# A change to a kernel

A Trainium2 kernel in raw Bass. Each change is traced through the code before it is run; then its result is given, and at the end why.

## The inputs

From the reference program:

~~~python
D_MODEL = 2048
BATCH = 1
SEQ = 256
DEPTH = 1
N_META = 16
BLOCK = 128
PAD = BLOCK - N_META
EPS = 1e-6
NEG = -1e30
FOX_HEADS = 8
FOX_HEAD_DIM = D_MODEL // 16
FOX_WIDTH = FOX_HEADS * FOX_HEAD_DIM
CONV_CH = D_MODEL // 2
CONV_K = 3
GLA_HEADS = 4
GLA_DK = D_MODEL // 16
GLA_DV = D_MODEL // 8
GLA_RANK = 16
GLA_TAU = 16.0
D_FF = D_MODEL * 11 // 4
MLP_CONV_K = 3
SPLIT_SIZES = (FOX_WIDTH, FOX_WIDTH, FOX_WIDTH, FOX_HEADS,
               CONV_CH, CONV_CH, CONV_CH,
               GLA_HEADS * GLA_DK, GLA_HEADS * GLA_DK, GLA_HEADS * GLA_DV, GLA_HEADS * GLA_DV, GLA_RANK,
               D_MODEL, D_MODEL, D_MODEL)
N_IN = sum(SPLIT_SIZES)
SPLIT_POINTS = tuple(sum(SPLIT_SIZES[:i + 1]) for i in range(len(SPLIT_SIZES) - 1))
FOX_F_START = 3 * FOX_WIDTH
kernel_name = 'hybrid_fox_shortconv_gla_block'
_drawn_inputs = setup_inputs
def setup_inputs(seed: int = 0) -> dict:
    key = jax.random.key(seed)
    ks = jax.random.split(key, 20)
    def nrm(k, shape, scale):
        return jax.random.normal(k, shape, jnp.float32) * scale
    w_in = nrm(ks[3], (DEPTH, D_MODEL, N_IN), D_MODEL ** -0.5)
    w_in = w_in.at[:, :, FOX_F_START:FOX_F_START + FOX_HEADS].multiply(0.1)
    return {
        'x': nrm(ks[0], (BATCH, SEQ, D_MODEL), 1.0),
        'meta_tokens': nrm(ks[1], (N_META, D_MODEL), 1.0),
        'norm1_g': 1.0 + nrm(ks[2], (DEPTH, D_MODEL), 0.1),
        'w_in': w_in,
        'fox_b_f': 3.0 + nrm(ks[4], (DEPTH, FOX_HEADS), 0.1),
        'gate_b': nrm(ks[5], (DEPTH, 3 * D_MODEL), 0.01),
        'conv_w': nrm(ks[6], (DEPTH, CONV_K, CONV_CH), CONV_K ** -0.5),
        'gla_w_g2': nrm(ks[7], (DEPTH, GLA_RANK, GLA_HEADS * GLA_DK), GLA_RANK ** -0.5),
        'gla_b_g': nrm(ks[8], (DEPTH, GLA_HEADS * GLA_DK), 0.1),
        'gla_norm_g': 1.0 + nrm(ks[9], (DEPTH, GLA_HEADS * GLA_DV), 0.1),
        'w_a_o': nrm(ks[10], (DEPTH, FOX_WIDTH, D_MODEL), FOX_WIDTH ** -0.5),
        'w_b_o': nrm(ks[11], (DEPTH, CONV_CH, D_MODEL), CONV_CH ** -0.5),
        'w_c_o': nrm(ks[12], (DEPTH, GLA_HEADS * GLA_DV, D_MODEL), (GLA_HEADS * GLA_DV) ** -0.5),
        'w_o': nrm(ks[13], (DEPTH, D_MODEL, D_MODEL), D_MODEL ** -0.5),
        'norm2_g': 1.0 + nrm(ks[14], (DEPTH, D_MODEL), 0.1),
        'w_up': nrm(ks[15], (DEPTH, D_MODEL, 2 * D_FF), D_MODEL ** -0.5),
        'mlp_conv_w': nrm(ks[16], (DEPTH, MLP_CONV_K, 2 * D_FF), MLP_CONV_K ** -0.5),
        'w_down': nrm(ks[17], (DEPTH, D_FF, D_MODEL), D_FF ** -0.5),
        'final_norm_g': 1.0 + nrm(ks[18], (D_MODEL,), 0.1),
    }
def setup_inputs(seed=0):
    import zlib
    import numpy as np
    out = dict(_drawn_inputs(seed))
    spreads = {}
    factors = {'fox_b_f': 50.656, 'gate_b': 24.155, 'gla_b_g': 4.522}
    for name, (base, spread) in spreads.items():
        noise = np.random.default_rng([zlib.crc32(name.encode()), seed]).standard_normal(out[name].shape)
        drawn = base * np.exp(spread * noise) if base else spread * noise
        out[name] = __import__('jax').numpy.asarray(drawn.astype(out[name].dtype))
    for name, factor in factors.items():
        out[name] = (out[name] * factor).astype(out[name].dtype)
    return out
~~~

## The kernel

This version passes the check below. Parts that the changes do not touch are left out, as marked.

~~~python
from contextlib import ExitStack
import concourse.bass as bass
from concourse import mybir
ALU = mybir.AluOpType
ACT = mybir.ActivationFunctionType
F32 = mybir.dt.float32
F32R = mybir.dt.float32r
AX_X = mybir.AxisListType.X
P = 128
EPS = 1e-6
NEG = -1e30
SLOTS = 4
# ... lines 13 to 41 left out
def hybrid_layer(nc, x, meta_tokens, norm1_g, w_in, fox_b_f, gate_b, conv_w, gla_w_g2, gla_b_g,
                 gla_norm_g, w_a_o, w_b_o, w_c_o, w_o, norm2_g, w_up, mlp_conv_w, w_down,
                 final_norm_g, out):
    _, SEQ, D = x.shape
    META = meta_tokens.shape[0]
    T = META + SEQ
# ... lines 48 to 52 left out
    GH = GK // P
    GV = w_c_o.shape[1]
# ... lines 55 to 70 left out
    DV = GV // GH
    assert META == 4 * SB and SEQ == 2 * P and FW == CH == GV == 8 * P and DV == 2 * P and CONV_K == 3
# ... lines 73 to 91 left out
    BLK = 32
    VTOK_DMAS = (P // BLK) * (1 + P // BLK)
    GV_DMAS = VTOK_DMAS
    PT_DMAS = (P // BLK) * (2 + P // BLK)
    DK = KJ * COLS // DCOLS
    DQ = FT // DK
    BR_SET, BR_PER = (0, 0), (4, 4)
# ... lines 99 to 101 left out
    GT_SET = tuple(BR_SET[s] + BR.trips * BR_PER[s] for s in range(2))
# ... lines 103 to 105 left out
    with ExitStack() as ctx:
        def sem(name):
            return ctx.enter_context(nc.semaphore(name))
# ... lines 109 to 111 left out
        ps = ctx.enter_context(nc.psum_tensor("ps", [P, 8, 512], F32))
        AUX = [ps[:, 4 + b, :] for b in range(4)]
# ... lines 114 to 169 left out
        blockd = sb("blockd", [P, T], F32, brt)
        every = sb("every", [P, P + SB], F32, brt)
        lmask = sb("lmask", [P, NA + NB], F32, brt)
        fv = sb("fv", [P, 2, T], F32, brt)
# ... lines 174 to 177 left out
        gvm = spare[:, 5 * P:5 * P + 3 * BLK].rearrange("p (g x) -> p g x", x=BLK)
# ... lines 179 to 182 left out
        fvm = sb("fvm", [P, 2, BLK], F32, brt)
# ... lines 184 to 186 left out
        sch = sb("sch", [BLK, 2, BLK], F32, brt)
# ... lines 188 to 192 left out
        eb = sb("eb", [P, T], F32, gates)
# ... lines 194 to 200 left out
        gvt = gvk[:, 0:4, :].rearrange("p g v -> p (g v)").rearrange("p (c v) -> p c v", c=2)
        gvt0 = gvk0[:, 0:2, :].rearrange("p g v -> p (g v)")
        kdtok, kdtok0 = gvk[:, 4, :], gvk0[:, 2, :]
        state = sb("state", [P, 2, DV], F32, brt)
        cc, ch = fv[:, :, 0:NC], fk[:, :, 0:NC]
        gr = gv[:, :, 0:NQ]
        fvb = gv[:].rearrange("p h t -> p (h t)")[:, 0:2 * SEQ].rearrange("p (h t) -> p h t", h=2)
# ... lines 208 to 216 left out
        att = sc[:, 0, 0:T]
        ptm = sb("ptm", [P, 2, 2, BLK], F32, late)
# ... lines 219 to 243 left out
        H2T_DMAS = 2 * (P // BLK) ** 2
# ... lines 245 to 253 left out
        set_free = [sem("set0_free"), sem("set1_free")]
        vec = sem("vec")
        x_in = [sem(f"x_in{c}") for c in range(4)]
        xa_in, xa_ps, xa_copied, wg2_in = sem("xa_in"), sem("xa_ps"), sem("xa_copied"), sem("wg2_in")
        g1_in, g1_ps, g1_ok = sem("g1_in"), sem("g1_ps"), sem("g1_ok")
        narrow_in, narrow_ok = sem("narrow_in"), sem("narrow_ok")
        par_in = sem("par_in")
        small_in = sem("small_in")
        sp_turn = sem("sp_turn")
        const_set, mask_step = sem("const_set"), sem("mask_step")
        narrow_zero = sem("narrow_zero")
        par_t, par_ok = sem("par_t"), sem("par_ok")
        xt_ps, xt_copied, xt_odd_copied, x_squared = sem("xt_ps"), sem("xt_copied"), sem("xt_odd_copied"), sem("x_squared")
        warm_set, pads_zero = sem("warm_set"), sem("pads_zero")
        msum_ps, stat_inv, stat_root, diag_ready, rs1_ps, rs1_ready = (
            sem(n) for n in ("msum_ps", "stat_inv", "stat_root", "diag_ready", "rs1_ps", "rs1_ready"))
        sel_ready = sem("sel_ready")
        xg_hi, xg_lo = sem("xg_hi"), sem("xg_lo")
        narrow_ps, nrw_ready, f_abs = sem("narrow_ps"), sem("nrw_ready"), sem("f_abs")
        z_ps, z_abs, z_min, z_exp, z_log, f_log = (sem(n) for n in ("z_ps", "z_abs", "z_min", "z_exp", "z_log", "f_log"))
        gate_ready = sem("gate_ready")
        b_ready = sem("b_ready")
        c_ready, ctok_ps, ctok_copied = sem("c_ready"), sem("ctok_ps"), sem("ctok_copied")
        bh_ready, eb_ready = sem("bh_ready"), sem("eb_ready")
        tri_sub, off_sub, tri_exp, off_exp = sem("tri_sub"), sem("off_sub"), sem("tri_exp"), sem("off_exp")
        off_abs, off_masked = sem("off_abs"), sem("off_masked")
        kd_ready, off_ready, tri_ready, qe_ready = sem("kd_ready"), sem("off_ready"), sem("tri_ready"), sem("qe_ready")
        gvb_ready, gvt_in = sem("gvb_ready"), sem("gvt_in")
        off_ps, tri_ps, st0_ps, st1_ps = sem("off_ps"), sem("tri_ps"), sem("st0_ps"), sem("st1_ps")
        st0_ready, st1_ready, att_ready, go_ps, go_copied = (sem(n) for n in ("st0_ready", "st1_ready", "att_ready", "go_ps", "go_copied"))
        gsq_sum = sem("gsq_sum")
        gstat_ps, gstat_inv, gstat_root = sem("gstat_ps"), sem("gstat_inv"), sem("gstat_root")
        crow_out, crep_in, cmask_step, cmask_ready, fvb_ready, vtok_in, score_ps = sem("crow_out"), sem("crep_in"), sem("cmask_step"), sem("cmask_ready"), sem("fvb_ready"), sem("vtok_in"), sem("score_ps")
        smax_ready, p_exp, p_ready, ptb_ready, pt_in, pv_ps = (sem(n) for n in ("smax_ready", "p_exp", "p_ready", "ptb_ready", "pt_in", "pv_ps"))
        r_silu, oc_full, oc_hi, oa_hi, oa_lo, ob_full, ob_hi, bo_lo = (sem(n) for n in ("r_silu", "oc_full", "oc_hi", "oa_hi", "oa_lo", "ob_full", "ob_hi", "bo_lo"))
        mix_full, mix_hi, mix_lo = sem("mix_full"), sem("mix_hi"), sem("mix_lo")
        h2_hi, h2_lo, h2_squared, h2sq_sum = (sem(n) for n in ("h2_hi", "h2_lo", "h2_squared", "h2sq_sum"))
        r2_ps, r2_step, r2_inv, r2_root = sem("r2_ps"), sem("r2_step"), sem("r2_inv"), sem("r2_root")
        gate_conv, gate_silu, act_full, act_hi, act_lo = (sem(n) for n in ("gate_conv", "gate_silu", "act_full", "act_hi_ok", "act_lo_ok"))
        gf_in, h2b_ready, h2t_in, y_squared, y_gained = (sem(n) for n in ("gf_in", "h2b_ready", "h2t_in", "y_squared", "y_gained"))
        fst_inv, fst_root, fst_ready, y_scaled, y_scaled_act, y_out = (
            sem(n) for n in ("fst_inv", "fst_root", "fst_ready", "y_scaled", "y_scaled_act", "y_out"))
        last_ps, last_sum, last_squared, most_ps, most_sum = (sem(n) for n in ("last_ps", "last_sum", "last_squared", "most_ps", "most_sum"))
        def panel(buf, s):
            return buf[:, s, :].rearrange("p (j n) -> p j n", j=KJ)
        def wide(buf, s):
            return buf[:, s, :].rearrange("p (j n) -> p j n", n=DCOLS)
        def part(ph, i, q, buf):
            at = DPAD + ph.slot(q) * KJ * COLS - (DAT if ph is DN and i * DN.n + q >= SLOTS else 0)
            return buf[:, at:at + KJ * COLS]
        def streamed(i, q, buf):
            return part(DN, i, q, buf).rearrange("p (j n) -> p j n", n=DCOLS)
        def store(eng, g, b):
            eng.dma_start(out[0, b * P:(b + 1) * P, g * DCOLS:(g + 1) * DCOLS], ybuf[:, g, b, :]).then_inc(y_out, 16)
        def tiles(buf, s, j, n):
# ... lines 309 to 324 left out
        def _(sp):
# ... lines 326 to 378 left out
            for i in range(DN.trips):
                for q in range(DN.n):
# ... lines 381 to 387 left out
                    if i == 0 and q == SLOTS:
                        sp.wait_ge(set_free[1], DN_SET[1])
# ... lines 390 to 395 left out
        def _(pool):
# ... lines 397 to 407 left out
            masks = [(blocks(blockd[:, 0:META], 1, SB), META // SB, SB, SB),
                     (blocks(blockd[:, META:T], 2, SB), P // SB, SB, SB)]
# ... lines 410 to 446 left out
            pool.wait_ge(ctok_copied, 1)
            for i in range(BR.trips):
# ... lines 449 to 457 left out
                for vb in range(P // BLK):
                    own = slice(vb * BLK, (vb + 1) * BLK)
                    nc.gpsimd.dma_start(gvk0[0:META, :, own], gvm[vb * BLK:vb * BLK + META, :, :]).then_inc(gvt_in, 16)
                    for tb in range(P // BLK):
                        rows = slice(tb * BLK, (tb + 1) * BLK)
                        nc.gpsimd.dma_start(gvk[rows, :, own], gvb[own, :, rows]).then_inc(gvt_in, 16)
                pool.wait_ge(fvb_ready, i + 1)
                if i > 0:
                    pool.wait_ge(pv_ps, i)
                for fb in range(P // BLK):
                    own = slice(fb * BLK, (fb + 1) * BLK)
                    nc.gpsimd.dma_start(vtok0[0:META, :, own], fvm[fb * BLK:fb * BLK + META, :, :]).then_inc(vtok_in, 16)
                    for tb in range(P // BLK):
                        nc.gpsimd.dma_start(vtok[tb * BLK:(tb + 1) * BLK, :, own],
                                            fvb[own].rearrange("p h (c t) -> p (h c) t", c=2)[:, :, tb * BLK:(tb + 1) * BLK]
                                            ).then_inc(vtok_in, 16)
                pool.wait_ge(crep_in, 32 * (i + 1))
                pool.wait_ge(st1_ready, i + 1)
                parts = ((P, 0, T, ctok[:, 1, :]), (P, T, META + P, ctok[:, 0, :]), (QM, T + META + P, META, ctok0[:]))
                for h in range(2):
                    for rows, at, keys, own in parts:
                        ins = nc.gpsimd.tensor_scalar(cmask[0:rows, h, at:at + keys], crep[0:rows, h, 0:keys], -1.0,
                                                      own[0:rows, 2 * i + h:2 * i + h + 1], ALU.mult, ALU.add)
# ... lines 481 to 490 left out
                for qb in range(P // BLK):
                    rows, at = slice(qb * BLK, (qb + 1) * BLK), QM + qb * BLK
                    for c in range(2):
                        nc.gpsimd.dma_start(pt0[0:META, :, at + c * P:at + c * P + BLK],
                                            ptm[qb * BLK:qb * BLK + META, :, c, :]).then_inc(pt_in, 16)
                    for kb in range(P // BLK):
                        keys = slice(kb * BLK, (kb + 1) * BLK)
                        nc.gpsimd.dma_start(six[0][keys, :, rows], six[1][rows, :, keys]).then_inc(pt_in, 16)
            for g in range(NG):
                pool.wait_ge(h2b_ready, 4 * g + 4)
                for b in range(2):
                    for fb in range(P // BLK):
                        for tb in range(P // BLK):
                            at = b * P + tb * BLK
                            rows = ybuf[tb * BLK:(tb + 1) * BLK, g, b, :].rearrange("p (n f) -> p n f", f=P)
                            nc.gpsimd.dma_start(rows[:, :, fb * BLK:(fb + 1) * BLK],
                                                h2b[fb * BLK:(fb + 1) * BLK, :, at:at + BLK]).then_inc(h2t_in, 16)
# ... lines 508 to 513 left out
        def _(act):
# ... lines 515 to 577 left out
                    act.wait_ge(z_abs, 1)
                    nc.scalar.activation(lall[:], lall[:], ACT.Exp, scale=-1.0).then_inc(z_exp, 1)
                if q == 9:
                    act.wait_ge(z_exp, 1)
                    nc.scalar.activation(flog[:], flog[:], ACT.Ln, bias=ones[0:FH, 0:1]).then_inc(f_log, 1)
                    nc.scalar.activation(lall[:], lall[:], ACT.Ln, bias=ones[:, 0:1]).then_inc(z_log, 1)
            def mixers(i, q):
                if q == 0:
                    act.wait_ge(b_ready, i + 1)
                    nc.scalar.activation(bh[:], ball[:, bass.ds(i, 1), :].rearrange("p a t -> p (a t)"),
                                         ACT.Copy, scale=1.0 / 16).then_inc(bh_ready, 1)
                    act.wait_ge(bh_ready, i + 1)
                    nc.scalar.activation(eb[:], bh[:], ACT.Exp).then_inc(eb_ready, 1)
                if q == 3:
                    act.wait_ge(tri_sub, i + 1)
                    nc.scalar.activation(tri[:], tri[:], ACT.Exp).then_inc(tri_exp, 1)
                if q == 4:
                    act.wait_ge(off_sub, i + 1)
                    nc.scalar.activation(qk[:, :, META:T], qk[:, :, META:T], ACT.Abs)
                    nc.scalar.activation(qk[:, LV - 2:LV, 0:META], qk[:, LV - 2:LV, 0:META], ACT.Abs).then_inc(off_abs, 1)
                    nc.scalar.activation(kd[:], kd[:], ACT.Exp, scale=-1.0)
                    act.wait_ge(off_abs, i + 1)
                    nc.scalar.activation(qk[:, :, META:T], qk[:, :, META:T], ACT.Exp, scale=-1.0)
                    nc.scalar.activation(qk[:, LV - 2:LV, 0:META], qk[:, LV - 2:LV, 0:META], ACT.Exp, scale=-1.0).then_inc(off_exp, 1)
# ... lines 602 to 608 stand in the diff
                        ins = nc.scalar.activation(on[:, e, :], AUX[1 + 2 * e][:, Q0:T], ACT.Copy,
                                                   scale=par[:, bass.ds(i * 2 + (GN + e), 1)])
                    ins.then_inc(go_copied, 1)
                if q == 21:
                    act.wait_ge(gstat_inv, i + 1)
                    nc.scalar.activation(rstd[:, 0:NQ], rinv[:, 0:NQ], ACT.Sqrt).then_inc(gstat_root, 1)
                if i == 0 and q == 5:
                    act.wait_ge(ctok_ps, 1)
                    nc.scalar.copy(ctok[:].rearrange("p b h -> p (b h)"), AUX[3][:, 0:2 * FH])
                    nc.scalar.copy(ctok0[:], AUX[3][0:QM, 2 * FH:3 * FH]).then_inc(ctok_copied, 1)
                if q in (22, 23):
                    h = q - 22
                    act.wait_ge(smax_ready, i * 2 + (h + 1))
                    for part, rows, t in attention_parts(h):
                        ins = nc.scalar.activation(part, part, ACT.Exp,
                                                   bias=nmax[0:rows, h, t:t + 1], accum_out=psum_row[0:rows, h, t:t + 1])
                    ins.then_inc(p_exp, 1)
                if q == 25:
                    act.wait_ge(set_free[1], i * BR_PER[1] + (BR_SET[1] + 4))
                    nc.scalar.activation(sil[:], gr, ACT.Silu).then_inc(r_silu, 1)
                if q == 28:
                    act.wait_ge(oc_full, i + 1)
# ... lines 631 to 649 left out
            def gate_trip(i, first):
                for q in range(GT.n):
# ... lines 652 to 656 left out
                    if q in (3, 7, 11):
                        g = q // 4
                        act.wait_ge(set_free[g % 2], i * 3 + (GT_SET[g % 2] + (1 + g // 2)))
# ... lines 660 to 669 left out
            with act.Fori(0, WO.trips) as i:
                for q in range(WO.n):
                    round_panel(WO, i, q + LOOK)
                    if q % 4 == 3:
                        pair = q // 4
                        act.wait_ge(set_free[pair], i + (WO_SET[pair] + 1))
# ... lines 676 to 696 left out
            def down_trip(i):
                for q in range(DN.n):
# ... lines 699 to 703 left out
                    if q % DQ == DQ - 1 and g < NG - 1:
                        for b in range(2):
                            act.wait_ge(set_free[g % 2], DN_SET[g % 2] + 2 * (g // 2) + b + 1)
# ... lines 707 to 736 left out
        def _(dve):
            chain = [0, 0, 0]
            def link(ins):
                chain[2] += 1
                ins.then_inc(vec, 1)
# ... lines 742 to 759 left out
            def root_step(i, n):
                link(nc.vector.tensor_tensor(newt[:, 0:n], rstd[:, 0:n], rstd[:, 0:n], ALU.mult))
                linked(i)
                link(nc.vector.scalar_tensor_tensor(out=newt[:, 0:n], in0=newt[:, 0:n], scalar=-0.5, in1=var[:, 0:n],
                                                    op0=ALU.mult, op1=ALU.mult))
                linked(i)
                link(nc.vector.scalar_tensor_tensor(out=rstd[:, 0:n], in0=newt[:, 0:n], scalar=1.5, in1=rstd[:, 0:n],
                                                    op0=ALU.add, op1=ALU.mult))
                linked(i)
            def evacuate(dst, ph, i, q, st, n, a=0):
# ... lines 770 to 772 left out
                nc.vector.tensor_tensor(dst, acc, r, ALU.mult).then_inc(set_free[st], 1)
# ... lines 774 to 777 left out
            nc.vector.tensor_reduce(fsel[:], ident[:].rearrange("p (j r) -> p r j", r=NWC)[:, 0:FH, :], AX_X, ALU.add).then_inc(sel_ready, 1)
            nc.vector.tensor_reduce(msel[:], ident[:].rearrange("p (c m) -> p m c", m=META), AX_X, ALU.add).then_inc(sel_ready, 1)
# ... lines 780 to 782 left out
            link(nc.vector.memset(every[:], 0.0))
            linked(0)
            link(nc.vector.memset(subs(every[:])[:, :, 0:1], 1.0))
# ... lines 786 to 796 left out
            for c in range(4):
# ... lines 798 to 803 left out
                if c == 1:
                    dve.wait_ge(msum_ps, 1)
                    link(nc.vector.tensor_copy(sst[0:META, 3, 2:3], ps[0:META, 3, 0:1]))
            def first_branch(q):
                if q == 2:
                    linked(0)
                    dve.wait_ge(x_squared, 3)
                    link(nc.vector.tensor_scalar(sst[:, 0, 0:2], ssq[:, 0:2], 1.0 / D, EPS, ALU.mult, ALU.add))
                    link(nc.vector.tensor_scalar(sst[:, 0, 2:3], sst[:, 3, 2:3], 1.0 / D, EPS, ALU.mult, ALU.add))
                    linked(0)
                    nc.vector.reciprocal(sst[:, 1, :], sst[:, 0, :]).then_inc(stat_inv, 1)
                if q == 3:
                    dve.wait_ge(stat_root, 1)
                    link(nc.vector.tensor_tensor(sst[:, 4, :], sst[:, 2, :], sst[:, 2, :], ALU.mult))
                    linked(0)
                    link(nc.vector.scalar_tensor_tensor(out=sst[:, 4, :], in0=sst[:, 4, :], scalar=-0.5, in1=sst[:, 0, :],
                                                        op0=ALU.mult, op1=ALU.mult))
                    linked(0)
                    link(nc.vector.scalar_tensor_tensor(out=sst[:, 2, :], in0=sst[:, 4, :], scalar=1.5, in1=sst[:, 2, :],
                                                        op0=ALU.add, op1=ALU.mult))
# ... lines 824 to 835 left out
                if q == 6:
                    dve.wait_ge(z_ps, 2)
                    dve.wait_ge(small_in, 16)
                    for n in range(2):
                        nc.vector.tensor_scalar(fmin[:, n * FS:(n + 1) * FS], ZB[n][0:FH, T:T + FS], bf[:, 0:1], 0.0, ALU.add, ALU.min)
                    for g in range(GH):
                        dve.wait_ge(z_ps, g + 1)
                        ins = nc.vector.tensor_scalar(zall[:, g, :], ZB[g][:, 0:T], par[:, BG + g:BG + g + 1], 0.0, ALU.add, ALU.min)
                    ins.then_inc(z_min, 1)
                if q == 10:
                    dve.wait_ge(z_min, 1)
                    dve.wait_ge(f_log, 1)
                    nc.vector.tensor_tensor_scan(crow, fmin[:], flog[:], 0.0, ALU.add, ALU.subtract).then_inc(c_ready, 1)
                    dve.wait_ge(z_log, 1)
                    for g in range(GH):
                        for a, b in ((0, META), (META, META + P), (META + P, T)):
                            ins = nc.vector.tensor_tensor_scan(ball[:, g, a:b], zall[:, g, a:b], lall[:, g, a:b], 0.0, ALU.add, ALU.subtract)
# ... lines 853 to 857 left out
            def mixers(i, q):
# ... lines 859 to 877 left out
                if q == 5:
                    dve.wait_ge(set_free[0], i * BR_PER[0] + (BR_SET[0] + 2))
                    dve.wait_ge(off_exp, i + 1)
                    nc.vector.tensor_tensor(kd[:], kd[:], gqk[:, 1, 0:META + P], ALU.mult).then_inc(kd_ready, 1)
                    for n, level in enumerate(LEVELS):
                        a = 0 if 2 * level <= META else META
                        first, second = halves(qk[:, n, a:T], level)
                        nc.vector.tensor_tensor(first, first, halves(gqk[:, 1, a:T], level)[0], ALU.mult)
                        ins = nc.vector.tensor_tensor(second, second, halves(gqk[:, 0, a:T], level)[1], ALU.mult)
                    ins.then_inc(off_ready, 1)
                    dve.wait_ge(eb_ready, i + 1)
                    nc.vector.tensor_tensor(qe[:], gqk[:, 0, :], eb[:], ALU.mult).then_inc(qe_ready, 1)
                if q in (6, 7, 8):
                    if q == 6:
                        dve.wait_ge(tri_exp, i + 1)
                    for r in ((0,), (1,), (2, 3))[q - 6]:
                        ins = nc.vector.tensor_tensor(tri_r(r), tri_r(r), k16[:, :, r:r + 1].broadcast_to([P, NSB, SB - r]), ALU.mult)
                    if q == 8:
                        link(ins)
                if q in (9, 10, 11):
                    if q == 9:
                        linked(0)
                    for r in ((0,), (1,), (2, 3))[q - 9]:
# ... lines 901 to 912 stand in the diff
                            own = lprod[:, LEVEL_AT[n]:LEVEL_AT[n] + P].rearrange("p (c i t) -> p c i t", c=2, t=level)
                            link(nc.vector.tensor_tensor(second, second, own, ALU.add))
# ... lines 915 to 937 stand in the diff
                    dve.wait_ge(gstat_ps, i + 1)
                    link(nc.vector.tensor_scalar(var[:, 0:NQ], AUX[0][:, 0:NQ], 1.0 / DV, EPS, ALU.mult, ALU.add))
                    linked(0)
                    nc.vector.reciprocal(rinv[:, 0:NQ], var[:, 0:NQ]).then_inc(gstat_inv, 1)
                if q == 23:
                    dve.wait_ge(gstat_root, i + 1)
                    root_step(0, NQ)
                    dve.wait_ge(go_copied, i + 1)
                    link(nc.vector.tensor_tensor(on, on, rstd[:, 0:NQ].unsqueeze(1).broadcast_to([P, 2, NQ]), ALU.mult))
                if q in (21, 22):
                    h = q - 21
                    S = AUX[1 + 2 * h]
                    dve.wait_ge(score_ps, i * 2 + (h + 1))
                    dve.wait_ge(cmask_ready, i + 1)
                    nc.vector.tensor_tensor(sc[:, h, 0:T + META + P], S[:, 0:T + META + P], cmask[:, h, 0:T + META + P], ALU.add)
                    link(nc.vector.tensor_tensor(sch[0:QM, h, 0:META], S[0:QM, T + META + P:432],
                                                 cmask[0:QM, h, T + META + P:432], ALU.add))
                    linked(0)
                    for part, rows, t in attention_parts(h):
                        ins = nc.vector.tensor_reduce(nmax[0:rows, h, t:t + 1], part, AX_X, ALU.max, negate=True)
                    ins.then_inc(smax_ready, 1)
                if q == 24:
                    for h in range(2):
                        dve.wait_ge(p_exp, i * 2 + (h + 1))
                        link(nc.vector.reciprocal(pinv[:, h, :], psum_row[:, h, :]))
# ... lines 963 to 967 left out
                if q == 24:
                    dve.wait_ge(p_ready, i * 2 + 2)
                    for h in range(2):
                        nc.vector.transpose(out=ptb[:, h, 0:P], in_=sc[:, h, T + META:T + META + P])
                        nc.vector.transpose(out=ptb[:, h, P:3 * P], in_=sc[:, h, META:T])
                        nc.vector.transpose(out=ptm[:, h, 0, :], in_=sc[:, h, T:T + BLK])
                        nc.vector.transpose(out=ptm[:, h, 1, :], in_=sc[:, h, 0:BLK])
                        ins = nc.vector.transpose(out=pt0[0:BLK, h, 0:BLK], in_=sch[:, h, :])
# ... lines 976 to 990 left out
                if q == 3:
                    pair_done(BR, i, q + SCQ)
                    nc.vector.tensor_tensor(gqk[:, 1, :], ps[:, 1, 0:T], rs1[:], ALU.mult)
                    nc.vector.scalar_tensor_tensor(out=gqk[:, 0, Q0:T], in0=ps[:, 0, Q0:T], scalar=float(P) ** -0.5, in1=rs1[:, Q0:T],
                                                   op0=ALU.mult, op1=ALU.mult).then_inc(set_free[0], 1)
                if q == 19:
                    pair_done(BR, i, q + SCQ)
                    nc.vector.scalar_tensor_tensor(out=fq[:, :, Q0:T], in0=pset(0, NC)[:, :, QW:], scalar=float(P) ** -0.5,
                                                   in1=rs1[:, Q0:T].unsqueeze(1).broadcast_to([P, 2, NQ]),
                                                   op0=ALU.mult, op1=ALU.mult).then_inc(set_free[0], 1)
                if q in (7, 11, 15, 23):
                    if q == 15:
                        dve.wait_ge(gvt_in, (i + 1) * GV_DMAS * 16)
                    if q == 23:
                        dve.wait_ge(vtok_in, (i + 1) * VTOK_DMAS * 16)
                    dst, a, n = {7: (gv[:], 0, T), 11: (fv[:], 0, T), 15: (fk[:], 0, T), 23: (gr, Q0, NQ)}[q]
                    evacuate(dst, BR, i, q + SCQ, (q // 4) % 2, n, a)
                if q == 7:
                    dve.wait_ge(set_free[1], i * BR_PER[1] + (BR_SET[1] + 2))
                    dve.wait_ge(kd_ready, i + 1)
                    for e in range(2):
                        for c in range(2):
                            nc.vector.transpose(out=gvb[:, 2 * c + e, :], in_=gv[:, e, META + c * P:META + (c + 1) * P])
                        nc.vector.transpose(out=gvm[:, e, :], in_=gv[:, e, 0:BLK])
                    nc.vector.transpose(out=gvb[:, 4, :], in_=kd[:, META:META + P])
                    nc.vector.transpose(out=gvm[:, 2, :], in_=kd[:, 0:BLK]).then_inc(gvb_ready, 1)
            def conv_branch(i, q):
# ... lines 1018 to 1021 left out
                if q == 8:
                    dve.wait_ge(set_free[1], i * BR_PER[1] + (BR_SET[1] + 1))
                    dve.wait_ge(set_free[0], i * BR_PER[0] + (BR_SET[0] + 1))
                    link(nc.vector.tensor_tensor(cc, cc, ch, ALU.mult))
                if q == 9:
                    linked(0)
                    for k in range(CONV_K):
                        for n in range(2):
# ... lines 1030 to 1032 left out
                            else:
                                ins = nc.vector.scalar_tensor_tensor(out=cy[:, n, :], in0=cc[:, n, k:k + NQ], scalar=tap,
                                                                     in1=cy[:, n, :], op0=ALU.mult, op1=ALU.add)
                        link(ins)
                        linked(0)
                if q == 10:
                    link(nc.vector.tensor_tensor(cy, cy, rs1[:, Q0:T].unsqueeze(1).broadcast_to([P, 2, NQ]), ALU.mult))
# ... lines 1040 to 1059 left out
            def gate_trip(i, first):
                if not first:
                    trip(1)
                for q in range(GT.n):
# ... lines 1064 to 1069 left out
                    if q == 13:
                        dve.wait_ge(gate_ready, i * 3 + 1)
                        pair_done(GT, i, q)
                        nc.vector.tensor_tensor(mixf[:], pset(1, NC)[:, :, QW:], gate[:, 0], ALU.mult).then_inc(set_free[1], 1)
                    if q == 15:
                        dve.wait_ge(gate_ready, i * 3 + 2)
                        dve.wait_ge(set_free[1], i * 3 + (GT_SET[1] + 2))
                        pair_done(GT, i, q)
                        nc.vector.tensor_tensor(mixt[:], pset(0, NC)[:, :, QW:], gate[:, 1], ALU.mult).then_inc(set_free[0], 1)
                        dve.wait_ge(gate_ready, i * 3 + 3)
                        dve.wait_ge(set_free[0], i * 3 + (GT_SET[0] + 3))
                        link(nc.vector.tensor_tensor(mixf[:], mixf[:], mixt[:], ALU.add))
                        linked(0 if first else i)
                    if q == 17:
# ... lines 1084 to 1087 left out
                        nc.vector.tensor_tensor(mixt[:], pset(1, NC)[:, :, QW:], gate[:, 2], ALU.mult).then_inc(set_free[1], 1)
                        dve.wait_ge(set_free[1], i * 3 + (GT_SET[1] + 3))
                        nc.vector.tensor_tensor(mixf[:], mixf[:], mixt[:], ALU.add).then_inc(mix_full, 1)
# ... lines 1091 to 1098 left out
            link(nc.vector.memset(sqsum[:], 0.0))
            linked(0)
            straight_done()
            with dve.Fori(0, WO.trips) as i:
                for q in range(WO.n):
                    split_panel(WO, i, q + LOOK)
                    if q % 4 == 3:
# ... lines 1106 to 1108 left out
                        nc.vector.tensor_tensor(hT[:, at, Q0:T], hT[:, at, Q0:T], pset(pair, NC)[:, :, QW:], ALU.add).then_inc(set_free[pair], 1)
                        dve.wait_ge(h2_squared, i * 2 + (pair + 1))
                        for n in range(2):
                            nc.vector.tensor_tensor(sqsum[:, 0:NQ], sqsum[:, 0:NQ], osqm[:, n, :], ALU.add).then_inc(h2sq_sum, 1)
# ... lines 1113 to 1120 left out
            def up_trip(i, first, group=None):
                trip(5)
                for q in range(UP.n):
                    if group is not None and q < 4:
                        if group == 0:
                            dve.wait_ge(set_free[0], UP_SET[0])
                            dve.wait_ge(set_free[1], UP_SET[1])
# ... lines 1128 to 1131 left out
                    if first and q == 1:
                        dve.wait_ge(r2_ps, 1)
                        nc.vector.tensor_scalar(var[:, 0:NQ], AUX[0][:, 0:NQ], 1.0 / D, EPS, ALU.mult, ALU.add).then_inc(r2_step, 1)
                        dve.wait_ge(r2_step, 1)
                        nc.vector.reciprocal(rinv[:, 0:NQ], var[:, 0:NQ]).then_inc(r2_inv, 1)
                    if first and q == 2:
# ... lines 1138 to 1143 left out
                        nc.vector.scalar_tensor_tensor(out=rstd[:, 0:NQ], in0=newt[:, 0:NQ], scalar=1.5, in1=rstd[:, 0:NQ],
                                                       op0=ALU.add, op1=ALU.mult).then_inc(r2_step, 1)
                        dve.wait_ge(r2_step, 4)
                    if q % 4 == 3:
# ... lines 1148 to 1150 left out
                        nc.vector.tensor_tensor(uu[:], pset(half, NC)[:, :, QW:], rstd[:, 0:NQ].unsqueeze(1).broadcast_to([P, 2, NQ]),
                                                ALU.mult).then_inc(set_free[half], 1)
                        dve.wait_ge(set_free[half], i + (UP_SET[half] + 1))
                        for k in range(CONV_K):
                            for n in range(2):
# ... lines 1156 to 1158 left out
                                else:
                                    ins = nc.vector.scalar_tensor_tensor(out=y[:, n, :], in0=uu[:, n, k:k + SEQ], scalar=tap,
                                                                         in1=y[:, n, :], op0=ALU.mult, op1=ALU.add)
                            if k == CONV_K - 1 and not half:
                                ins.then_inc(gate_conv, 1)
                            else:
                                link(ins)
# ... lines 1166 to 1178 left out
            def down_trip(i):
                for q in range(DN.n):
                    if not (i == DN.trips - 1 and q + LOOK >= DN.n):
                        split_panel(DN, i, q + LOOK)
                    if q % DQ == DQ - 1:
# ... lines 1184 to 1188 left out
                        for b in range(2):
                            nc.vector.tensor_tensor(ybuf[:, g, b, :], ybuf[:, g, b, :], ps[:, 2 * (g % 2) + b, :],
                                                    ALU.add).then_inc(set_free[g % 2], 1)
            for i in range(DN.trips):
                down_trip(i)
            def add_last(b, part):
# ... lines 1195 to 1198 left out
                nc.vector.tensor_tensor(own, own, acc, ALU.add).then_inc(last_sum, 1)
            def add_most():
                dve.wait_ge(most_ps, 1)
                own = ybuf[:, NG - 1, 1, :]
                nc.vector.tensor_tensor(own, own, ps[:, 2 * ((NG - 1) % 2) + 1, :], ALU.add).then_inc(most_sum, 1)
                dve.wait_ge(most_sum, 1)
            def mean_last(b, part, into):
                dve.wait_ge(last_squared, b + part + 1)
                link(nc.vector.scalar_tensor_tensor(out=into, in0=ysq[:, b, NG - 1 + part:NG + part], scalar=-4.0 / D,
                                                    in1=ysum[:, 1, b:b + 1], op0=ALU.mult, op1=ALU.add))
# ... lines 1209 to 1212 left out
            def refine_last(b):
                root = tokst[:, 2, b:b + 1]
                dve.wait_ge(fst_root, b + 1)
                link(nc.vector.scalar_tensor_tensor(out=tokst[:, 3, b:b + 1], in0=root, scalar=tokst[:, 0, b:b + 1],
                                                    in1=root, op0=ALU.mult, op1=ALU.mult))
                linked(0)
                nc.vector.scalar_tensor_tensor(out=root, in0=tokst[:, 3, b:b + 1], scalar=3.0, in1=root,
                                               op0=ALU.add, op1=ALU.mult).then_inc(fst_ready, 1)
# ... lines 1221 to 1228 left out
            link(nc.vector.tensor_reduce(ysum[:, 0, :], ysq[:, :, 0:NG - 1], AX_X, ALU.add))
            linked(0)
            link(nc.vector.tensor_scalar(ysum[:, 1, :], ysum[:, 0, :], -4.0 / D, -4.0 * EPS, ALU.mult, ALU.add))
# ... lines 1232 to 1249 left out
        def _(pe):
# ... lines 1251 to 1297 left out
            def first_branch(q):
# ... lines 1299 to 1306 left out
                    nc.tensor.transpose(AUX[0][:, 0:NPAR], prow[0:NPAR, 0, :], ident[0:NPAR, 0:NPAR])
                    nc.tensor.transpose(AUX[0][:, NPAR:NPAR + NCV], prow[0:NCV, 1, :], ident[0:NCV, 0:NCV])
                    for k in range(CONV_K):
                        at = NPAR + NCV + k * 2 * FT
                        ins = nc.tensor.transpose(AUX[0][:, at:at + 2 * FT], prow[0:2 * FT, 2 + k, :], ident[0:2 * FT, 0:2 * FT])
                    ins.then_inc(par_t, 1)
                if q == 5:
                    pe.wait_ge(diag_ready, 1)
                    nc.tensor.matmul(AUX[3][:, 0:T], ones[:], diag[:], start=True, stop=True).then_inc(rs1_ps, 1)
                if q == 5:
                    pe.wait_ge(narrow_ok, 1)
                    for k in range(KT // 4):
                        for j in range(4):
                            ins = nc.tensor.matmul(AUX[1][NWC * j:NWC * (j + 1), 0:T], nws[:, 4 * j + k, :], hT[:, 4 * j + k, :],
                                                   start=k == 0, stop=k == KT // 4 - 1, tile_position=(0, NWC * j))
                    ins.then_inc(narrow_ps, 1)
                if q == 6:
                    pe.wait_ge(nrw_ready, 1)
                    pe.wait_ge(wg2_in, 64)
                    pe.wait_ge(rs1_ready, 1)
                    pe.wait_ge(set_free[0], 1)
                    for n in range(2):
                        nc.tensor.matmul(ZB[n][0:FH, T:T + FS], fsel[:], nrw[:, n * FS:(n + 1) * FS], start=True, stop=True)
# ... lines 1330 to 1336 stand in the diff
                        for c in range(2):
                            tok = slice(META + c * P, META + (c + 1) * P)
                            if level == 32:
                                moving, w = qk[:, n, tok], P
                            else:
                                moving, w = halves(qk[:, n, tok], level)[1], P // 2
                            nc.tensor.matmul(out_[:, at + c * w:at + (c + 1) * w], qk[:, n, tok], moving, start=True, stop=True)
                    for n in range(2):
                        at = META_AT - NA + n * META
# ... lines 1346 to 1362 stand in the diff
                pe.wait_ge(qe_ready, i + 1)
                for e in range(2):
                    o = AUX[1 + 2 * e]
                    cols = slice(e * P, (e + 1) * P)
                    ins = nc.tensor.matmul(o[:, 0:META], gvt0[:, cols], att[:, 0:META], start=True, stop=True)
                    for c in range(2):
                        tok = slice(META + c * P, META + (c + 1) * P)
                        nc.tensor.matmul(o[:, tok], gvt[:, c, cols], att[:, tok], start=True, stop=False)
                        ins = nc.tensor.matmul(o[:, tok], state[:, c, cols], qe[:, tok], start=False, stop=True)
                ins.then_inc(go_ps, 1)
            def fox_scores(i):
                pe.wait_ge(set_free[0], i * BR_PER[0] + (BR_SET[0] + 4))
                pe.wait_ge(set_free[1], i * BR_PER[1] + (BR_SET[1] + 3))
                pe.wait_ge(go_copied, i + 1)
                for h in range(2):
                    S = AUX[1 + 2 * h]
                    nc.tensor.matmul(S[:, 0:T], fq[:, h, META + P:T], fk[:, h, 0:T], start=True, stop=True)
                    nc.tensor.matmul(S[:, T:T + META + P], fq[:, h, META:META + P], fk[:, h, 0:META + P], start=True, stop=True)
                    nc.tensor.matmul(S[0:QM, T + META + P:432], fq[:, h, Q0:META], fk[:, h, 0:META], start=True,
                                     stop=True).then_inc(score_ps, 1)
            def fox_rows():
                pe.wait_ge(c_ready, 1)
                pe.wait_ge(z_abs, 1)
                pe.wait_ge(z_min, 1)
                for c in range(2):
                    nc.tensor.transpose(AUX[3][:, c * FH:(c + 1) * FH], crow[:, META + c * P:META + (c + 1) * P], ident[0:FH, 0:FH])
                nc.tensor.transpose(AUX[3][0:QM, 2 * FH:3 * FH], crow[:, Q0:META], ident[0:FH, 0:FH]).then_inc(ctok_ps, 1)
            def fox_output(i):
                pe.wait_ge(pt_in, (i + 1) * PT_DMAS * 16)
                pe.wait_ge(vtok_in, (i + 1) * VTOK_DMAS * 16)
                for h in range(2):
                    o = AUX[1 + 2 * h]
                    nc.tensor.matmul(o[:, Q0:T], vtok0[:, h, :], pt0[:, h, :], start=True, stop=False)
                    nc.tensor.matmul(o[:, META:T], vtok[:, 2 * h, :], pt[:, h, 0:2 * P], start=False, stop=False)
                    ins = nc.tensor.matmul(o[:, META + P:T], vtok[:, 2 * h + 1, :], pt[:, h, 2 * P:3 * P], start=False, stop=True)
# ... lines 1398 to 1404 stand in the diff
                    nc.tensor.matmul(AUX[0][:, 0:NQ], ones[:], osq[:, 0, :], start=True, stop=True).then_inc(gstat_ps, 1)
                    fox_scores(i)
                if q == 34:
                    fox_output(i)
                if i == 0 and q == 4:
                    fox_rows()
            window = [(C0, NC)] * 3 + [(0, T)] * 4 + [(C0, NC)] * 2
            for i in range(BR.trips):
                for q in range(BR.n):
                    pair = q // 4
                    st = (0, 1, 2, 0, 1, 0, 1, 0, 1)[pair]
                    before = (0, 0, 0, 1, 1, 2, 2, 3, 3)[pair]
                    if q % 4 == 0 and pair != 2 and i + before > 0:
                        pe.wait_ge(set_free[st], i * BR_PER[st] + (BR_SET[st] + before))
                    if i == 0 and pair == 0:
                        pe.wait_ge(xg_lo, 2 * (q + 1))
                    if i == 0 and q == 8:
                        pe.wait_ge(par_ok, 1)
                    if i == 0 and q == 12:
                        pe.wait_ge(z_abs, 1)
                        pe.wait_ge(z_min, 1)
                    if i > 0 and q == 8:
# ... lines 1427 to 1436 left out
            def gate_trip(i, first):
                for q in range(GT.n):
# ... lines 1439 to 1448 left out
                    if kq == 0:
                        pe.wait_ge(set_free[st], i * 3 + (GT_SET[st] + before))
# ... lines 1451 to 1459 left out
            with pe.Fori(0, WO.trips) as i:
                for q in range(WO.n):
                    st, kq = q // 4, q % 4
                    if kq == 0:
                        pe.wait_ge(set_free[st], i + WO_SET[st])
# ... lines 1465 to 1467 left out
            def up_trip(i, first):
                for q in range(UP.n):
                    st, kq = q // 4, q % 4
                    if kq == 0:
                        pe.wait_ge(set_free[st], i + UP_SET[st])
# ... lines 1473 to 1502 left out
            def down_trip(i):
                for q in range(DN.n - SLOTS if i == DN.trips - 1 else DN.n):
                    g, kq = 2 * i + q // DQ, q % DQ
                    st = g % 2
                    if kq == 0:
                        pe.wait_ge(set_free[st], DN_SET[st] + 2 * (g // 2))
# ... lines 1509 to 1542 left out
~~~

## The check

Each version is built for the chip and then run in the instruction-level simulator with its race detector on. The run must end, and the outputs must be finite and agree with the reference within bounds. A version can fail by a data race, a semaphore race, a deadlock, NaN or inf, wrong values, a read of memory that it has not written, or a refusal by the build. The simulator fills memory that was never written with NaN and refuses most reads of bytes that still belong to an earlier tile.

## Change 1, to the kernel above

~~~diff
--- before.py
+++ after.py
@@ -602,7 +602,7 @@
                 if q == 15:
                     act.wait_ge(st0_ps, i + 1)
                     nc.scalar.copy(state[:, 0, :], AUX[3][:, 0:DV]).then_inc(st0_ready, 1)
-                if q == 17:
+                if q == 18:
                     act.wait_ge(go_ps, i + 1)
                     nc.scalar.activation(osq[:], ps[:, 5:8:2, Q0:T], ACT.Square)
                     for e in range(2):
@@ -901,12 +901,24 @@
                         ins = nc.vector.tensor_tensor(tri_r(r), tri_r(r), q16[:, :, r:SB], ALU.mult)
                     if q == 11:
                         ins.then_inc(tri_ready, 1)
-                if q == 10:
+                if q == 12:
+                    dve.wait_ge(set_free[0], i * BR_PER[0] + (BR_SET[0] + 3))
+                    for h in range(2):
+                        nc.vector.transpose(out=fvm[:, h, :], in_=fv[:, h, 0:BLK])
+                        ins = nc.vector.transpose(out=fvb[:, h, :], in_=fv[:, h, META:T])
+                    ins.then_inc(fvb_ready, 1)
+                if q == 15:
                     dve.wait_ge(off_ps, i + 1)
                     nc.vector.tensor_tensor(lprod[:, 0:NA], AUX[1][:, 0:NA], lmask[:, 0:NA], ALU.mult)
                     nc.vector.tensor_tensor(lprod[:, NA:NA + NB], AUX[2][:, 0:NB], lmask[:, NA:NA + NB], ALU.mult).then_inc(off_masked, 1)
-                if q == 11:
+                    dve.wait_ge(st0_ready, i + 1)
+                    dve.wait_ge(st1_ps, i + 1)
+                    nc.vector.scalar_tensor_tensor(out=state[:, 1, :], in0=state[:, 0, :], scalar=eb[:, META + P - 1:META + P],
+                                                   in1=AUX[3][:, DV:2 * DV], op0=ALU.mult, op1=ALU.add).then_inc(st1_ready, 1)
+                if q == 16:
                     dve.wait_ge(off_masked, i + 1)
+                    dve.wait_ge(tri_ps, i + 1)
+                    nc.vector.tensor_tensor(att, AUX[0][:, 0:T], blockd[:], ALU.mult)
                     for n, level in enumerate(LEVELS):
                         if level != 32:
                             second = lprod[:, 0:2 * P].rearrange("p (c i t) -> p c i t", c=2, t=2 * level)[:, :, :, level:]
@@ -915,23 +927,10 @@
                             linked(0)
                     link(nc.vector.tensor_tensor(lprod[:, META_AT:META_AT + META], lprod[:, META_AT:META_AT + META],
                                                  lprod[:, META_AT + META:META_AT + 2 * META], ALU.add))
-                if q == 12:
-                    dve.wait_ge(set_free[0], i * BR_PER[0] + (BR_SET[0] + 3))
-                    for h in range(2):
-                        nc.vector.transpose(out=fvm[:, h, :], in_=fv[:, h, 0:BLK])
-                        ins = nc.vector.transpose(out=fvb[:, h, :], in_=fv[:, h, META:T])
-                    ins.then_inc(fvb_ready, 1)
-                if q == 15:
-                    dve.wait_ge(tri_ps, i + 1)
-                    link(nc.vector.tensor_tensor(att, AUX[0][:, 0:T], blockd[:], ALU.mult))
                     linked(0)
                     nc.vector.tensor_tensor(att[:, 0:META], att[:, 0:META], lprod[:, META_AT:META_AT + META], ALU.add)
                     nc.vector.tensor_tensor(att[:, META:T], att[:, META:T], lprod[:, 0:2 * P], ALU.add).then_inc(att_ready, 1)
-                    dve.wait_ge(st0_ready, i + 1)
-                    dve.wait_ge(st1_ps, i + 1)
-                    nc.vector.scalar_tensor_tensor(out=state[:, 1, :], in0=state[:, 0, :], scalar=eb[:, META + P - 1:META + P],
-                                                   in1=AUX[2][:, 0:DV], op0=ALU.mult, op1=ALU.add).then_inc(st1_ready, 1)
-                if q == 18:
+                if q == 19:
                     dve.wait_ge(go_copied, i + 1)
                     nc.vector.tensor_tensor(osq[:, 0, :], osq[:, 0, :], osq[:, 1, :], ALU.add).then_inc(gsq_sum, 1)
                 if q == 21:
@@ -1330,7 +1329,10 @@
                     for g in range(GH):
                         nc.tensor.matmul(ZB[g][:, 0:T], wg2[:, g * P:(g + 1) * P], nrw[:], start=True, stop=True).then_inc(z_ps, 1)
             def gla_state_parts(i, q):
-                if q == 9:
+                if q == 14:
+                    pe.wait_ge(ctok_copied, 1)
+                    pe.wait_ge(gvt_in, (i + 1) * GV_DMAS * 16)
+                    pe.wait_ge(tri_ready, i + 1)
                     pe.wait_ge(off_ready, i + 1)
                     for n, level in enumerate(LEVELS):
                         out_, at = (AUX[1], LEVEL_AT[n]) if LEVEL_AT[n] < NA else (AUX[2], LEVEL_AT[n] - NA)
@@ -1346,17 +1348,12 @@
                         ins = nc.tensor.matmul(AUX[2][:, at:at + META], qk[:, LV - 2 + n, 0:P], qk[:, LV - 2 + n, 0:META],
                                                start=True, stop=True)
                     ins.then_inc(off_ps, 1)
-                if q == 14:
-                    pe.wait_ge(ctok_copied, 1)
-                    pe.wait_ge(off_masked, i + 1)
-                    pe.wait_ge(gvt_in, (i + 1) * GV_DMAS * 16)
                     nc.tensor.matmul(AUX[3][:, 0:DV], kdtok0, gvt0, start=True, stop=True).then_inc(st0_ps, 1)
-                    pe.wait_ge(tri_ready, i + 1)
+                    nc.tensor.matmul(AUX[3][:, DV:2 * DV], kdtok, gvt[:, 0, :], start=True, stop=True).then_inc(st1_ps, 1)
                     for r in range(SB):
                         ins = nc.tensor.matmul(subs(AUX[0][:, 0:T])[:, :, r:SB], every[:, SB - r:SB - r + P], tri_r(r),
                                                start=(r == 0), stop=(r == SB - 1))
                     ins.then_inc(tri_ps, 1)
-                    nc.tensor.matmul(AUX[2][:, 0:DV], kdtok, gvt[:, 0, :], start=True, stop=True).then_inc(st1_ps, 1)
             def gla_output(i):
                 pe.wait_ge(st1_ready, i + 1)
                 pe.wait_ge(att_ready, i + 1)
@@ -1398,7 +1395,7 @@
                 ins.then_inc(pv_ps, 1)
             def mixers(i, q):
                 gla_state_parts(i, q)
-                if q == 16:
+                if q == 17:
                     gla_output(i)
                 if q == 20:
                     pe.wait_ge(gsq_sum, i + 1)
~~~

### Trace

1. Hunks in order.
 - ACT: the `go_ps` block moves from q 17 to q 18 (`osq`, `on`, AUX[1], AUX[3]).
 - DVE: the `off_ps` mask step moves from q 10 to q 15 (`lprod`, AUX[1], AUX[2]). The `state[:, 1]` update now comes before `att` and reads `AUX[3][:, DV:2 * DV]`. The `att` multiply and the `lprod` sums sit at q 16. The `gsq_sum` add moves to q 19.
 - PE: the off-diagonal matmuls move from q 9 to q 14. The `off_masked` wait goes. st1 moves from AUX[2] to the second half of AUX[3], ahead of the tri matmuls. `gla_output` moves to q 17.

2. Does the new AUX[3] slice fit? `AUX = [ps[:, 4 + b, :] ...]`, so AUX[3] is physical bank 7, with 512 fp32. `DV == 2 * P` gives 256, so st0 has columns 0:256 and st1 has 256:512. Each is one closed group. The Trainium skill's PSUM page says that a starting matmul clears bits over the whole bank and leaves data alone. st0 has already stopped, so its values survive.

3. Does the cross-engine order wait in a circle? Take i = 0. DVE raises `tri_ready` to 1 at q 11 and performs the `fvb` transposes at q 12. PE at q 14 needs `ctok_copied` 1, `gvt_in` GV_DMAS*16 = 4*5*16 = 320, `tri_ready` 1 and `off_ready` 1. None of these needs DVE q 15. PE then raises `off_ps`, `st0_ps`, `st1_ps` and `tri_ps` to 1. ACT q 15 raises `st0_ready` and DVE q 15 raises `st1_ready`. DVE q 16 raises `att_ready`, PE q 17 `go_ps`, ACT q 18 `go_copied`, DVE q 19 `gsq_sum`, and PE q 20 takes it. Later trips use the same waits at i + 1. No cycle shows in the printed lines.

4. Is losing `pe.wait_ge(off_masked, i + 1)` safe for AUX[1] and AUX[2]? PE no longer writes st1 into AUX[2]. The next AUX[1] writer printed is `gla_output`, after `att_ready`, which DVE issues after `dve.wait_ge(off_masked, i + 1)`. AUX[1] is closed by that wait. Later reuse of AUX[2] is in left-out lines, after the same chain.

5. Is `att` complete before the adds, now that its `link` is gone? The multiply is followed by the linked `lprod` adds and `linked(0)`. VectorE is a strict FIFO queue, and the final linked add is later than the multiply, so its completion count covers the multiply. The sums of `lprod` follow the `off_masked` wait. This path holds.

6. Who touches bank 7 after `st0_ps`? PE issues:
 `nc.tensor.matmul(AUX[3][:, 0:DV], kdtok0, gvt0, ...).then_inc(st0_ps, 1)`
 `nc.tensor.matmul(AUX[3][:, DV:2 * DV], kdtok, gvt[:, 0, :], ...).then_inc(st1_ps, 1)`
 with no wait between. ACT at q 15 does `act.wait_ge(st0_ps, i + 1)` and then `nc.scalar.copy(state[:, 0, :], AUX[3][:, 0:DV])`. At i = 0 the copy is released by `st0_ps` = 1 while st1 is still streaming 256 columns into bank 7, all four quadrants. ACT does not wait on `st1_ps`, and PE does not wait on `st0_ready`.

7. Do disjoint columns excuse it? The skill's PSUM page says that TensorE writing and ScalarE reading one bank and quadrant at once collide, disjoint columns included, with an error and wrong read data. The old code put st1 in bank 6 behind `off_masked`, so the ACT copy had bank 7 alone. The pair recurs on every trip, middle and last alike.

8. Is the DVE read of bank 7 also exposed? It waits `st0_ready` and `st1_ps`, so both the ACT copy and the st1 write are over. The next PE write there, in `gla_output`, waits `st1_ready`. Those accesses are ordered.

9. Pool starts `cmask` after `pool.wait_ge(st1_ready, i + 1)`. Formerly that count came after DVE's `tri_ps` wait and the `att` adds. Now it can rise before the tri matmuls finish reading `tri` and before `lprod` is used. Whether `cmask` shares bytes with either stands in left-out placement lines, so this remains only a possible second race.

10. Weighing: the waits complete and the arithmetic is otherwise intact. The first expected failure is the unordered ScalarE read and TensorE write in bank 7, from the first branch trip. Any `cmask` overlap would fall in the same class. The forecast is a data race in the form of a PSUM bank conflict.

Verdict before the run: it fails with a data race (chance of passing: 9 in 100).

### Result

The version failed with a data race.

~~~text
PsumBankConflict: PSUM bank conflict (core 0): Activation READ(ps) and the earlier PE WRITE(ps) both use PSUM bank 7, partitions 0-31, and nothing orders them: the earlier instruction is PE instruction #750 and engine Activation is only synchronized with PE instructions through #749.
Prior Instruction I-5997 :  PE Matmult out=[dt.float32@ps_set+3840:[[4096, 128], [1, 256]]] in=[dt.float32@gvk_set:[[640, 128], [1, 256]], dt.float32@gvk_set+512:[[640, 128], [1, 128]]] start_tensor_calc=True stop_tensor_calc=True tile_size=(128, 128) tile_position=(0, 0)  update:S[st1_ps]++1
Current Instruction I-1689 : ACT TensorCopy wait:S[st0_ps]>=1 out=[dt.float32@state_set:[[512, 128], [1, 256]]] in=[dt.float32@ps_set+3584:[[4096, 128], [1, 256]]]  update:S[st0_ready]++1
~~~

## Trying a fix

Steps 6 and 7 found this: PE #750 is st1, writing bank 7 from ps+3840; the ACT copy, released by `st0_ps`, covers only #749. ACT must also await `st1_ps`. Step 9's early `st1_ready` likewise weakened Pool's guard; `att_ready` restores it.

~~~diff
--- before.py
+++ after.py
@@ -473,5 +473,5 @@
                                             ).then_inc(vtok_in, 16)
                 pool.wait_ge(crep_in, 32 * (i + 1))
-                pool.wait_ge(st1_ready, i + 1)
+                pool.wait_ge(att_ready, i + 1)
                 parts = ((P, 0, T, ctok[:, 1, :]), (P, T, META + P, ctok[:, 0, :]), (QM, T + META + P, META, ctok0[:]))
                 for h in range(2):
@@ -602,4 +602,5 @@
                 if q == 15:
                     act.wait_ge(st0_ps, i + 1)
+                    act.wait_ge(st1_ps, i + 1)
                     nc.scalar.copy(state[:, 0, :], AUX[3][:, 0:DV]).then_inc(st0_ready, 1)
                 if q == 18:
~~~

PE raises `st1_ps` without needing ACT, so the added wait orders both bank 7 writes before the copy and closes no circle. DVE raises `att_ready` after `st1_ready` and after `tri_ps`, so Pool regains its former order. It is needed by neither producer. The remaining risk is a left-out buffer overlap exposed by the later off-diagonal reads or `lprod` writes, which the first fault may have hidden; a pass is more likely. Chance of passing: 77 in 100.

The patched version passed the check.

The run confirms that the two waits together pass; the patched version was not run on a chip. The ScalarE wait cures the fault and gives up overlap of the copy with st1. The Pool wait adds order that the message did not call for: it guesses at left-out placement of `cmask`, was not tested alone, and gives up `cmask` work beside the tri matmuls and the `att` steps. The try was wrong that PE raises `st1_ps` without needing ACT: PE first waits for `ctok_copied`, `off_ready` and `tri_ready`, and these need earlier ScalarE steps. None of them needs the copy at q 15, so the added wait still closes no circle. Another place to mend was PE: a wait for `st0_ready` between the st0 and st1 matmuls would order the same pair the other way round. That was not run.

## Why change 1 failed

The deciding rule is in the Trainium skill's PSUM page: TensorE and ScalarE need an order on one bank and quadrant, whichever columns they touch. Matmuls complete in program order, so the st1 count also covers st0. Before the change the bank 7 copy needed only `st0_ps`, since st1 went to another bank. The page reports `PSUM_COLLISION`, status 1004 and wrong read data where such accesses overlap on a chip.

The trace in hindsight. Step 6 decided it, with step 7 supplying the bank rule.

One false step. Step 4 says "Later reuse of AUX[2] is in left-out lines". A reuse is printed: the next trip's level matmuls at q 14 write AUX[2]. They wait for `off_ready` at i + 2 when counted from trip i, which VectorE raises only after passing trip i's `off_masked` wait, so the reuse is ordered.

Step 3's 4*5*16 = 320 recounts correctly.

Step 9 rested on the left-out placement of `cmask`. The failing run stopped at the bank conflict, and the patched version makes Pool wait for `att_ready`, so neither run settles whether the early `st1_ready` would have raced.

To carry over. When a matmul output is moved into the free half of a PSUM bank, check that every other engine's access to that bank in the same 32-partition quadrants is ordered with the new matmul, either before it or after it, whichever columns each touches. A wait on the matmul that made the reader's own columns does not order a later matmul into the other half.
